# A change to a kernel

A Trainium2 kernel in raw Bass. Each change is traced through the code before it is run; then its result is given, and at the end why.

## The inputs

From the reference program:

~~~python
D_MODEL = 1024
BATCH = 1
SEQ = 256
DEPTH = 2
CHUNK = 64
N_MIXERS = 2
N_CONV_LAYERS = (DEPTH + 1) // 2
N_MLA_LAYERS = DEPTH // 2
D_FF = 2816
FFN_RES_WEIGHT = 0.5
CONV_WIDTH = 31
N_HEADS = 8
QK_NOPE = 128
QK_ROPE = 64
V_HEAD = 128
Q_LORA = 512
KV_LORA = 256
ROPE_THETA = 10000.0
Q_BLOCK = 128
RMS_EPS = 1e-6
POS_OFFSET_MAX = 65536
DEPTH_2 = 1
GRID_W = 64
CTX_LEN = 256
HG_HEADS = 4
HG_DK = 128
HG_DV = 128
HG_KEY = HG_HEADS * HG_DK
HG_VAL = HG_HEADS * HG_DV
HG_CHUNK = 64
ATT_HEADS = 8
ATT_KV_HEADS = 2
ATT_HEAD_DIM = 64
ATT_GROUPS = ATT_HEADS // ATT_KV_HEADS
ATT_Q = ATT_HEADS * ATT_HEAD_DIM
ATT_KV = ATT_KV_HEADS * ATT_HEAD_DIM
ROPE_AXIS_DIM = ATT_HEAD_DIM // 2
N_EXPERTS = 16
EC_CAPACITY_FACTOR = 2
EXPERT_FF = 1024
IN_SPLITS = (HG_KEY, HG_KEY, HG_KEY, HG_VAL, HG_VAL, ATT_Q, ATT_KV, ATT_KV, D_MODEL, D_MODEL)
IN_COLS = 3 * HG_KEY + 2 * HG_VAL + ATT_Q + 2 * ATT_KV + 2 * D_MODEL
N_MOD = 6
NORM_EPS = 1e-6
_drawn_inputs = setup_inputs
def setup_inputs(seed=0):
    out = dict(first_inputs(seed))
    for name, value in second_inputs(seed + 1).items():
        if name != "x":
            out[name + "_2"] = value
    return out
def setup_inputs(seed=0):
    import zlib
    import numpy as np
    out = dict(_drawn_inputs(seed))
    spreads = {}
    factors = {'ffn_norm1': 4.048,
     'mix_norm': 3.57,
     'ffn_norm2': 4.658,
     'conv_norm': 3.602,
     'mla_q_norm': 8.0,
     'mla_kv_norm': 8.0,
     'ctx_2': 4.542,
     'b_mod_2': 3.941,
     'norm2_g_2': 3.02,
     'hg_norm_g_2': 4.694,
     'q_norm_g_2': 8.0,
     'k_norm_g_2': 8.0}
    for name, (base, spread) in spreads.items():
        noise = np.random.default_rng([zlib.crc32(name.encode()), seed]).standard_normal(out[name].shape)
        drawn = base * np.exp(spread * noise) if base else spread * noise
        out[name] = __import__('jax').numpy.asarray(drawn.astype(out[name].dtype))
    for name, factor in factors.items():
        out[name] = (out[name] * factor).astype(out[name].dtype)
    return out
~~~

## The kernel

This version passes the check below. Parts that the changes do not touch are left out, as marked.

~~~python
from contextlib import ExitStack
import numpy as np
import concourse.bass as bass
from concourse import mybir
F32 = mybir.dt.float32
F32R = mybir.dt.float32r
I32 = mybir.dt.int32
U8 = mybir.dt.uint8
BF16 = mybir.dt.bfloat16
ALU = mybir.AluOpType
ACT = mybir.ActivationFunctionType
AX_X = mybir.AxisListType.X
P = 128
# ... lines 14 to 36 left out
EXPERTS, CAP, EFF = 16, 32, 1024
# ... lines 38 to 149 left out
def build(nc, x, positions, ffn_norm1, ffn1_w1, ffn1_w3, ffn1_w2, mix_norm, ffn_norm2, ffn2_w1, ffn2_w3, ffn2_w2,
# ... lines 151 to 162 left out
    with ExitStack() as ctx:
# ... lines 164 to 170 left out
        ps = ctx.enter_context(nc.psum_tensor("banks", [P, 8, 512], F32))
        def banks(first, n):
            return ps[:, first:first + n, :].rearrange("p b c -> p (b c)")
# ... lines 174 to 209 left out
        zero_w = sb("zero_w", [P, 512], BF16)
# ... lines 211 to 277 left out
        cos_t, sin_t, ang, turns, pos_f = (r2.take(T) for _ in range(5))
# ... lines 279 to 406 left out
        x_banks = banks(0, 4).rearrange("p (k t) -> p k t", t=T)
# ... lines 408 to 439 left out
        def _(sp):
# ... lines 441 to 601 left out
            sp.wait_ge(sem("h_seeded"), TT)
# ... lines 603 to 621 left out
        def _(pe):
# ... lines 623 to 638 left out
            for _ in range(WARM_UP):
                mm(banks(7, 1), zero_w[:, 0:P], zero_w[:, :], start=True, stop=True)
# ... lines 641 to 653 left out
            def sum_squares(m, k_tiles, n, bank, first=0, weights=None, at=0):
                per = k_tiles // SQ_PIECES[m]
                for i in range(k_tiles):
# ... lines 657 to 659 left out
                    last = mm(ps[:, bank, 0:n], w, squares[:, first + i, at:at + n],
                              start=(i == 0), stop=(i == k_tiles - 1))
                last.then_inc(sem("sumsq_ready"), 1)
            def keep_warm(n):
                for _ in range(n):
                    mm(banks(6, 1), zero_w[:, 0:P], zero_w[:, :], start=True, stop=True)
            x_in = xn[:, :, T:2 * T]
            def ffn(f):
# ... lines 668 to 674 left out
                def clear(b):
                    if f > 0:
                        pe.wait_ge(sem("h_updated"), 4 * (UPDATES[f] - 1) + b + 1)
                    mm(banks(b, 1), zero_w[:, 0:P], zero_w[:, :], start=True, stop=False, skip_group_check=True)
                def up(n, bank, more, first=False, between=None):
                    for o in range(2):
# ... lines 681 to 683 left out
                        for k in range(KD):
# ... lines 685 to 688 left out
                            last = mm3(ps[:, bank, o * T:o * T + T], n, o, k, lambda part: x_split[:, part, k, :],
                                       start=(k == 0), stop=(k == KD - 1))
                        last.then_inc(half_done, 1)
                def down(n, c, more_slot, more, final=False):
                    pe.wait_ge(sem("hid_split_ready"), steps + c + 1 + more)
                    for o in range(2):
                        wait_split(n, o, more_slot)
                        for d in range(KD):
                            last = mm3(ps[:, d // 2, (d % 2) * T:(d % 2) * T + T], n, o, d,
                                       lambda part: hid_split[:, c % 2, part, o, :],
                                       start=False, stop=False, skip_group_check=True)
                            if final and o == 1 and d in (1, 3, 5):
# ... lines 701 to 721 left out
                down(n0 + 32, FF_STEPS - 1, 0, 0, final=True)
            def split_product(n, bank, first=None):
                for o in range(2):
                    wait_split(n, o)
                    for k in range(KD):
                        if first is not None and o == 0 and k % 2 == 0:
                            wait_x(first, k // 2 + 1)
                        last = mm3(ps[:, bank, o * T:o * T + T], n, o, k, lambda part: x_split[:, part, k, :],
# ... lines 730 to 761 left out
            def mod_product(c, cond, bank):
                for half in range(2):
                    n = MOD_SLOT[c] + half
                    wait_full(pe, n)
                    for j in range(4):
                        last = mm(ps[32 * j:32 * j + 32, bank, :], cond[:, 4 * half + j, :],
                                  slot(n)[:, 512 * j:512 * j + 512], start=(half == 0), stop=(half == 1))
                    done(last)
            def turn_mod(c, rows, bank, column):
                pe.wait_ge(sem("mod_copied"), c + 1)
                for b in range(4):
                    last = mm(ps[:, bank, column + 2 * b:column + 2 * b + 2], rows[:, c % 2, P * b:P * b + P],
# ... lines 774 to 813 left out
            for _ in range(KEEP_WARM):
                mm(banks(5, 1), zero_w[:, 0:P], zero_w[:, :], start=True, stop=True)
# ... lines 816 to 1086 left out
            pe.wait_ge(sem("state_ready"), 1)
            pe.wait_ge(sem("q_dec_ready"), 1)
            for hd in range(HG_HEADS):
                o = ps[:, 2 + hd // 2, (hd % 2) * T:(hd % 2) * T + T]
                for s in range(TT):
                    mm(o, hg_v[:, TT + s, hd * P:hd * P + P], hg_p[:, s, hd, :], start=(s == 0), stop=False)
                for dr in range(2):
                    last = mm(o, state0[:, dr, hd, :], q_dec[:, dr, hd, :], start=False, stop=(dr == 1))
            last.then_inc(sem("pe_mark"), 1)
            pe.wait_ge(sem("mod_taken"), 6)
            mod_product(11, cond_late, 6)
            pe.wait_ge(sem("hg_sq_ready"), 1)
            pe.wait_ge(sem("values_taken"), 1)
            pe.wait_ge(sem("proj_taken"), EARLY + 1)
            for c in range(2):
                last = mm(ps[:, c, :], ones[:, 0:P], o_sq[:, 2 * c:2 * c + 2, :].rearrange("p a t -> p (a t)"),
                          start=True, stop=True)
            last.then_inc(sem("pe_mark"), 1)
            turn_mod(11, mod_rows_end, 6, 0)
            pe.wait_ge(sem("mod_taken"), 7)
            project(EARLY + 1)
            pe.wait_ge(sem("att_ready"), 1)
            pe.wait_ge(sem("small_in"), 16 * 7)
            for k in range(KD):
                last = mm(ps[:, 7, 0:EXPERTS], mod[:, 3 * KD + k, 0:1].to_broadcast([P, P]), router[:, k, :],
                          start=(k == 0), stop=(k == KD - 1))
            last.then_inc(sem("pe_mark"), 1)
            pe.wait_ge(sem("hg_normed"), 1)
            pe.wait_ge(sem("proj_taken"), EARLY + 2)
            def att_scores(i):
                pair, t = i // TT, i % TT
                if i >= 2:
                    pe.wait_ge(sem("att_exp"), 2 * (i - 1))
                for half in range(2):
                    rows = slice(64 * half, 64 * half + 64)
                    last = mm(ps[:, 2 * (i % 2) + half, :], att_qr[rows, pair, t * P:t * P + P], att_kr[rows, pair // 2, :],
                              start=True, stop=True)
                last.then_inc(sem("att_scores"), 1)
            def att_turn(i):
                pe.wait_ge(sem("att_p"), i + 1)
                pe.wait_ge(sem("proj_taken"), EARLY + LATER)
                for half in range(2):
                    if i >= 1:
                        pe.wait_ge(sem("att_pt"), 2 * (i - 1) + half + 1)
                    for b in range(4):
                        last = pe.transpose(ps[:, 6 + half, b * P:b * P + P], att_p[:, i % 2, half, b * P:b * P + P], ident)
                    last.then_inc(sem("att_p_turned"), 1)
            def att_values(i):
                pair, t = i // TT, i % TT
                pe.wait_ge(sem("att_pt"), 2 * i + 2)
                v = slice((pair // 2) * ATT_HD, (pair // 2) * ATT_HD + ATT_HD)
                c = (pair % 2) * T + t * P
                for b in range(4):
                    for half in range(2):
                        last = mm(ps[64 * half:64 * half + 64, 4 + pair // 2, c:c + P], att_v[:, b, v],
                                  att_pt[:, i % 2, half, b, :], start=(b == 0), stop=(b == 3), skip_group_check=True)
                last.then_inc(sem("att_out"), 1)
            for i in range(PAIR_UNITS + 3):
                if i < PAIR_UNITS:
                    att_scores(i)
                if i == 1:
                    pe.wait_ge(sem("router_shift_ready"), 1)
                    project(EARLY + 2)
                if 2 <= i < PAIR_UNITS + 2:
                    att_turn(i - 2)
                if i >= 3:
                    att_values(i - 3)
            pe.wait_ge(sem("att_exp"), 2 * PAIR_UNITS)
            pe.wait_ge(sem("att_pt"), 2 * PAIR_UNITS)
            for br, src in ((0, o_hg), (1, o_att)):
                if br == 1:
                    pe.wait_ge(sem("o_att_ready"), 1)
                for j in range(2):
                    n = FIRST["branch"] + 2 * br + j
                    wait_full(pe, n)
                    if br == 1:
                        pe.wait_ge(sem("branch_taken"), j + 1)
                    for o in range(4):
                        for k in range(4):
                            last = mm(ps[:, 2 * j + o // 2, (o % 2) * T:(o % 2) * T + T],
# ... lines 1167 to 1172 stand in the diff
                    last = mm(ps[:, 2 * t + half, k * P:k * P + P], h[:, 4 * half + k, t * P:t * P + P], ident,
                              start=False, stop=False, skip_group_check=True)
                return last
            def routed(first):
                for k in range(first, first + 4):
                    g = 32 * (k % 4)
                    if k % 2 == 0:
                        pe.wait_ge(sem("h_updated"), 4 * 6 + k // 2 + 1 + (k == KD - 2))
                    last = mm(ps[g:g + 32, 4, 0:T], router_g[:, k, :], h[:, k, :], start=(k < 4), stop=(k >= 4))
                return last
            def row_sums(square, first=False, stop=False):
                for t in range(TT):
                    last = mm(ps[:, 5 + t, 0:1], square[:, t * P:t * P + P], ones[:, 0:1], start=first, stop=stop)
                return last
            for j in range(4):
                n = FIRST["w_out"] + j
                wait_full(pe, n)
                for o in range(2):
                    for k in range(KD):
                        if j == 0 and o == 0 and k % 4 == 0:
                            pe.wait_ge(sem("merged_ready"), k // 4 + 1)
                        last = mm(ps[:, 4 + j, o * T:o * T + T], slot(n)[:, k * 256 + o * P:k * 256 + o * P + P],
                                  merged[:, k, :], start=(k == 0), stop=(k == KD - 1))
                done(last)
                if j == 2:
                    pe.wait_ge(sem("mod_ready"), 4)
                    routed(0)
            pe.wait_ge(sem("h_updated"), 4 * 6 + 3)
            pe.wait_ge(sem("squares_added"), 7)
            row_sums(h_sq[:, 0, 0, :], first=True)
            row_sums(h_sq[:, 0, 1, :])
            routed(4).then_inc(sem("pe_mark"), 1)
            for a in range(2):
                pe.wait_ge(sem("squares_ready"), SQ_ALL + 4 + a)
                last = row_sums(h_sq[:, 3, a, :], stop=(a == 1))
            last.then_inc(sem("pe_mark"), 1)
            pe.wait_ge(sem("route_taken"), 1)
            for t in range(TT):
                last = mm(ps[:, 7, t * EXPERTS:(t + 1) * EXPERTS], route[:, t * P:t * P + P], const("group_sum"),
                          start=True, stop=True)
            last.then_inc(sem("pe_mark"), 1)
            seed(0, 0)
            pe.wait_ge(sem("aff_ready"), 1)
            for t in range(TT):
                last = pe.transpose(ps[0:EXPERTS, 4, t * P:t * P + P], aff[:, t, :], ident)
            last.then_inc(sem("pe_mark"), 1)
            seed(0, 1).then_inc(sem("h_seeded"), 1)
            seed(1, 0)
            seed(1, 1).then_inc(sem("h_seeded"), 1)
            pe.wait_ge(sem("mod_taken"), 7)
            for i in range(4):
                for r in range(4):
                    last = mm(ps[32 * r:32 * r + 32, 7, 4 * i:4 * i + 4],
                              ident.rearrange("p (c i) -> p i c", i=4)[:, i, :], gain_mod[:, 2:4, r:KD:4],
                              start=True, stop=True)
            last.then_inc(sem("pe_mark"), 1)
            pe.wait_ge(sem("std_ready"), len(NORMS) + 1)
            for k in range(KD):
# ... lines 1231 to 1236 stand in the diff
                                    ident[0:EXPERTS, 0:EXPERTS])
            last.then_inc(sem("pe_mark"), 1)
            def gather(k, bank, column):
                o = ps[:, bank, column:column + GROUP * CAP]
                for t in range(TT):
                    w = tok[:, t, :].rearrange("p (j c i) -> p j i c", j=2, i=4)[:, k // 4, k % 4, :]
                    last = mm(o, w, picks[:, t, :], start=(t == 0), stop=(t == TT - 1))
                return last
            def spread(e):
                pe.wait_ge(sem("pick_cur_ready"), e + 1)
                for t in range(TT):
                    for g in (0, 32, 64, 96):
                        last = mm(ps[g:g + 32, 7, T + t * P:T + t * P + P], pick_cur[:, t, :], ident, start=True, stop=True)
                last.then_inc(sem("spread_turned"), 1)
            def gather_pair(j):
                if j >= 2:
                    pe.wait_ge(sem("x_exp_taken"), j - 1)
                for k in (2 * j, 2 * j + 1):
                    last = gather(k, 5 + j % 2, (k % 2) * P)
                last.then_inc(sem("x_exp_product"), 1)
            def gather_group(group):
                pe.wait_ge(sem("pick_ready"), group + 1)
                for k in range(KD):
                    last = gather(k, 4 + k // 4, (k % 4) * P)
                    if k % 4 == 3:
                        last.then_inc(sem("x_exp_product"), 1)
            def take(i):
                pe.wait_ge(tile_full(i), tile_count(i))
                return tiles[i % TILES]
            def expert(e):
# ... lines 1267 to 1272 stand in the diff
                            for q in range(4):
                                last = mm(ps[32 * q:32 * q + 32, 4 + m, 0:256], src(2 * j + k),
                                          w[:, k * D + 256 * q:k * D + 256 * q + 256],
                                          start=(j == 0 and k == 0), stop=(j == 3 and k == 1))
                        else:
                            for half in range(2):
                                g = 32 * (2 * half + k)
                                last = mm(ps[g:g + 32, 6, :], src(2 * j + k),
                                          w[:, k * D + 512 * half:k * D + 512 * half + 512],
                                          start=(j == 0), stop=(j == 3))
                    done(last)
                if e == 0:
                    gather_pair(0)
                    gather_pair(1)
                else:
                    pe.wait_ge(sem("x_exp_taken"), 4 + 2 * group)
                for m in range(2):
                    for j in range(4):
                        if e == 0 and m == 0:
                            pe.wait_ge(sem("x_exp_taken"), j + 1)
                        product(m, j, lambda k: x_exp[:, k, own])
                        if e == 0 and m == 0 and j < 2:
# ... lines 1295 to 1300 stand in the diff
                    for half in range(2):
                        own = ident.rearrange("p (j half s) -> p half j s", half=2, s=CAP)[:, half, :, :]
# ... lines 1303 to 1308 stand in the diff
                        spread(e + 1)
# ... lines 1310 to 1315 stand in the diff
                        rows_ = slice(64 * half, 64 * half + 64)
                        last = mm(ps[:, 2 * t + half, :], spread_cur[rows_, t * P:t * P + P], y_e[rows_, :],
                                  start=False, stop=False, skip_group_check=True)
                    if final:
# ... lines 1320 to 1325 stand in the diff
            for e in range(EXPERTS):
                expert(e)
        @block.scalar
        def _(act):
            fn = act.activation
            act.wait_ge(sem("gains_ready"), 1)
            def square(src, first, n):
                k_tiles = src.shape[1]
                fn(squares[:, first:first + k_tiles, 0:n], src, ACT.Square).then_inc(sem("squares_ready"), 1)
            def square_pieces(before):
                fn(small[:, 28:29], eps_col[:, 0:1], ACT.Sqrt)
                for piece in range(4):
                    act.wait_ge(sem("h_updated"), before + piece + 1)
                    square(h[:, 2 * piece:2 * piece + 2, :], 2 * piece, T)
            def root(m, bank, dim, region=0, n=T, eps=eps_col):
                act.wait_ge(sem("sumsq_ready"), NORM[m])
                fn(std[:, region:region + n], ps[:, bank, 0:n], ACT.Sqrt, bias=eps[:, 0:1],
                   scale=1.0 / dim).then_inc(sem("std_ready"), 1)
            x_in = xn[:, :, T:2 * T]
            def split_hi(n, o, columns=True, more_halves=0, more_full=0):
                q = HALF[n] + o
                if q >= HALF_BUFS:
                    act.wait_ge(half_done, q - HALF_BUFS + 1 + more_halves)
                if o == 0:
                    wait_full(act, n, more_full)
                fn(half_part(n, o, 0), half_slot(n, o, columns), ACT.Copy).then_inc(sem("half_hi"), 1)
            def split_hi_slot(n, columns=True):
                for o in range(2):
                    split_hi(n, o, columns)
            def mod_copy(c, rows, bank):
                wait_done(act, MOD_SLOT[c] + 1)
                if c >= 2 and c != 6:
                    act.wait_ge(sem("mod_turned"), c - 1)
                fn(rows[:, c % 2, :], ps[:, bank, :], ACT.Copy).then_inc(sem("mod_copied"), 1)
            def start_products(n0, gain, updates, norm, bank):
                if n0 not in (FIRST["ffn0"], FIRST["ffn1"]):
                    split_hi_slot(n0)
                if n0 == FIRST["ffn1"]:
                    wait_done(act, FIRST["pw2"] + 3)
                elif n0 - 1 in HALF:
                    wait_done(act, n0 - 2)
                for k in range(KD):
                    if n0 == FIRST["ffn0"]:
                        if k % 2 == 0:
                            act.wait_ge(sem("x_turned"), k // 2 + 1)
                        if k == 4:
                            act.wait_ge(sem("first_half_in"), 16)
                            fn(half_part(n0, 0, 0), half_slot(n0, 0, True), ACT.Copy).then_inc(sem("half_hi"), 1)
                    elif k % 2 == 0:
                        act.wait_ge(sem("h_updated"), 4 * (updates - 1) + k // 2 + 1)
                    src = x_banks[:, k, :] if n0 == FIRST["ffn0"] else h[:, k, :]
                    ins = fn(x_split[:, 0, k, :], src, ACT.Copy, scale=gain[:, k:k + 1])
                    if k % 2 == 1:
                        ins.then_inc(sem("x_hi"), 1)
                if n0 == FIRST["ffn0"]:
                    wait_full(act, n0)
                    split_hi(n0, 1)
                split_hi(n0 + 1, 0)
                if n0 == FIRST["ffn0"]:
                    act.wait_ge(sem("h_loaded"), 4)
                square(h[:, :, :], 0, T)
                split_hi(n0 + 1, 1)
                if n0 == FIRST["ffn1"]:
                    mod_copy(5, mod_rows_late, 5)
                if n0 != FIRST["pw1"]:
                    split_hi(n0 + 2, 0)
                root(norm, bank, D)
            def ffn(f, gain):
                n0 = FIRST[f"ffn{f}"]
                steps = FF_STEPS * f
                start_products(n0, gain, UPDATES[f], f"ffn{f}", 7)
                def gate(c, more):
                    act.wait_ge(sem("gate_scaled"), steps + c + 1 + more)
                    fn(silu_gate[:, c % 2, :], silu_gate[:, c % 2, :], ACT.Silu).then_inc(sem("silu_ready"), 1)
                def hidden_hi(c, more):
                    act.wait_ge(sem("hidden_ready"), steps + c + 1 + more)
                    fn(hid_split[:, c % 2, 0, :, :], hidden[:, c % 2, :, :], ACT.Copy).then_inc(sem("hid_hi"), 1)
                def chunk(j, i, last=False):
                    n = n0 + 2 + 3 * j
                    split_hi(n, 1, True, 12 * i, 16 * i)
# ... lines 1406 to 1465 left out
            ctx_rows = banks(0, 4).rearrange("p (k t) -> p k t", t=T)
# ... lines 1467 to 1535 left out
            def take_keys(j):
                wait_done(act, FIRST["ukv"] + j)
                fn(k_nope[:, 4 * j:4 * j + 4, :].rearrange("p a t -> p (a t)"), banks(UKV_KEYS, 2), ACT.Copy)
# ... lines 1539 to 1663 left out
            fn(key_dec_t.rearrange("p d s c -> p (d s c)"), banks(0, 4), ACT.Copy).then_inc(sem("key_dec_t_ready"), 1)
            act.wait_ge(sem("pe_mark"), PE_MARK["att_sumsq"])
            fn(att_rinv, banks(4, 4), ACT.Ln, bias=eps_col[:, 0:1], scale=1.0 / ATT_HD).then_inc(sem("att_log"), 1)
# ... lines 1667 to 1669 left out
            fn(state0.rearrange("p d h v -> p (d h v)"), banks(2, 2), ACT.Copy).then_inc(sem("state_ready"), 1)
# ... lines 1671 to 1677 left out
            fn(o_sq.rearrange("p a t -> p (a t)"), banks(2, 2), ACT.Square).then_inc(sem("hg_sq_ready"), 1)
# ... lines 1679 to 1681 left out
            fn(o_flat, banks(0, 2), ACT.Ln, bias=eps_col[:, 0:1], scale=1.0 / P).then_inc(sem("hg_log"), 1)
# ... lines 1683 to 1710 left out
            fn(o_att.rearrange("p a t -> p (a t)"), banks(4, 2), ACT.Copy).then_inc(sem("o_att_ready"), 1)
# ... lines 1712 to 1725 left out
            for t in range(TT):
                act.wait_ge(sem("h_seeded"), t + 1)
                fn(tok[:, t, :], banks(2 * t, 2), ACT.Copy, scale=h_rinv[:, t:t + 1]).then_inc(sem("rows_copied"), 1)
# ... lines 1729 to 1745 left out
            for e in range(EXPERTS):
                final = e == EXPERTS - 1
# ... lines 1748 to 1752 left out
                if e % GROUP == GROUP - 1 and not final:
# ... lines 1754 to 1760 left out
                if not final:
# ... lines 1762 to 1764 left out
            for t in range(TT):
                act.wait_ge(sem("moe_out"), t + 1)
                fn(xn_flat[:, t * D:t * D + D], banks(2 * t, 2), ACT.Square,
# ... lines 1768 to 1772 left out
        def _(dve):
# ... lines 1774 to 1780 left out
            dve.memset(zero_w[:, :], 0.0).then_inc(sem("zero_set"), 1)
# ... lines 1782 to 1849 left out
            def ffn(f, after_slot=None, after=None, rows=x_split):
# ... lines 1851 to 1862 left out
                def scaled(c, dst, bank):
                    return dve.tensor_tensor(dst, ps[:, bank + c % 2, :].rearrange("p (k t) -> p k t", t=T), scale, ALU.mult)
# ... lines 1865 to 2026 left out
            def mod_take(first, n, bank, column):
                dve.wait_ge(sem("mod_turned"), first + n)
                row = ROWS_B["b_mod_2"] + 4 * first
                return dve.tensor_tensor(mod[:, 4 * first:4 * (first + n), :],
                                         ps[:, bank, column:column + 8 * n].rearrange("p (f c) -> p f c", c=2),
# ... lines 2032 to 2059 left out
            latent_ps = banks(0, 3).rearrange("p (k t) -> p k t", t=T)
# ... lines 2061 to 2111 left out
            turned = banks(ROPE_BANK, 3)[:, 0:5 * T].rearrange("p (a t) -> p a t", t=T)
# ... lines 2113 to 2234 left out
            def decayed(r_):
# ... lines 2236 to 2247 left out
                kf_l, _ = halves(key_f[:, :, T:2 * T], h_)
                _, kb_r = halves(key_b[:, :, T:2 * T], h_)
# ... lines 2250 to 2316 left out
            step(dve.tensor_tensor(sq[:, 0:4, :], banks(4, 2).rearrange("p (a t) -> p a t", t=T), sin_q, ALU.mult))
            step(dve.tensor_tensor(sq[:, 4:6, :], banks(7, 1).rearrange("p (a t) -> p a t", t=T), sin_k, ALU.mult))
# ... lines 2319 to 2349 left out
            for br, gate in ((0, gate_a), (1, gate_b)):
                for j in range(2):
                    wait_done(dve, FIRST["branch"] + 2 * br + j)
                    o = (merged if br == 0 else gate_b)[:, 4 * j:4 * j + 4, :]
                    dve.tensor_tensor(o, banks(2 * j, 2).rearrange("p (a t) -> p a t", t=T), gate[:, 4 * j:4 * j + 4, :],
# ... lines 2355 to 2461 left out
~~~

## The check

Each version is built for the chip and then run in the instruction-level simulator with its race detector on. The run must end, and the outputs must be finite and agree with the reference within bounds. A version can fail by a data race, a semaphore race, a deadlock, NaN or inf, wrong values, a read of memory that it has not written, or a refusal by the build. The simulator fills memory that was never written with NaN and refuses most reads of bytes that still belong to an earlier tile. The race detector takes semaphore waits and drains, with what follows from them, as order. Queue order serves between TensorE's matmuls and transposes, except in the row-tile case below; on another engine it does not order a compute instruction's write after an earlier compute instruction's read, whatever the distance. It also counts as data races, when nothing orders them, two engines on one PSUM bank and 32-partition quadrant, reads included; two matmuls from different row tiles of one tiling mode into one bank and quadrant; and two Pool instructions in which different Q7 cores both read or both write the same 16 partitions, the cores being counted from each operand's start partition. A wait on an engine's compute instruction covers its earlier compute instructions. Most reads of SBUF or PSUM bytes last written under another tensor's name are refused, padding included.

## Change 1, to the kernel above

~~~diff
--- before.py
+++ after.py
@@ -1167,6 +1167,9 @@
                                       slot(n)[:, k * 512 + o * P:k * 512 + o * P + P], src[:, k, :],
                                       start=(k == 0), stop=(k == 3))
                     done(last)
+            def awake(n):
+                for _ in range(n):
+                    mm(banks(3, 1), zero_w[:, 0:P], zero_w[:, :], start=False, stop=False, skip_group_check=True)
             def seed(t, half):
                 mm(banks(2 * t + half, 1), zero_w[:, 0:P], zero_w[:, :], start=True, stop=False, skip_group_check=True)
                 for k in range(4):
@@ -1231,6 +1234,7 @@
                 last = mm(ps[64 * (k // 4):64 * (k // 4) + 64, 5, (k % 4) * P:(k % 4) * P + P],
                           mod[:, 5 * KD + k, 0:1].to_broadcast([P, 64]), ident, start=True, stop=True)
             last.then_inc(sem("pe_mark"), 1)
+            awake(4)
             pe.wait_ge(sem("slots_chosen"), 1)
             for t in range(TT):
                 last = pe.transpose(ps[:, 6, t * EXPERTS:(t + 1) * EXPERTS], slot_t[0:EXPERTS, t * P:t * P + P],
@@ -1267,6 +1271,8 @@
                 group, own = e // GROUP, slice((e % GROUP) * CAP, (e % GROUP) * CAP + CAP)
                 final = e == EXPERTS - 1
                 def product(m, j, src):
+                    if final and m == 1 and j >= 2:
+                        awake(8)
                     w = take(12 * e + 4 * m + j)
                     for k in range(2):
                         if m < 2:
@@ -1295,6 +1301,8 @@
                             gather_pair(2 + j)
                     if e == 0 and m == 0:
                         spread(0)
+                if final:
+                    awake(2)
                 pe.wait_ge(sem("hid_ready"), e + 1)
                 pe.wait_ge(sem("spread_cur_ready"), e + 1)
                 for k in range(4):
@@ -1303,6 +1311,8 @@
                         last = mm(ps[64 * half:64 * half + 64, 7, 64 * k:64 * k + 64],
                                   hid_e.rearrange("p (c i) -> p i c", i=4)[:, k, :], own, start=True, stop=True)
                 last.then_inc(sem("hid_turned"), 1)
+                if final:
+                    awake(2)
                 pe.wait_ge(sem("hid_t_ready"), e + 1)
                 for j in range(4):
                     if j == 2 and not final:
@@ -1310,6 +1320,8 @@
                         if e % GROUP == GROUP - 1:
                             gather_group(group + 1)
                     product(2, j, lambda k: hid_t[:, k, :])
+                if final:
+                    awake(2)
                 pe.wait_ge(sem("y_ready"), e + 1)
                 for t in range(TT):
                     for half in range(2):
@@ -1320,6 +1332,7 @@
                         last.then_inc(sem("moe_out"), 1)
                 if not final:
                     last.then_inc(sem("spread_free"), 1)
+            awake(4)
             pe.wait_ge(sem("pick_ready"), 1)
             pe.wait_ge(sem("rows_copied"), TT)
             pe.wait_ge(sem("gate_rows_ready"), 1)
~~~

### Trace

1. The diff, hunk by hunk.
- Hunk 1 adds `awake(n)`: n matmuls of `zero_w[:, 0:P]` by `zero_w[:, :]` into `banks(3, 1)`, with `start=False, stop=False`.
- Hunk 2 adds `awake(4)` between a `pe_mark` increment and `pe.wait_ge(sem("slots_chosen"), 1)`.
- Hunk 3 adds `awake(8)` in `product` for the final expert, m == 1, j = 2 and 3.
- Hunk 4 adds `awake(2)` before `hid_ready` in the final expert.
- Hunk 5 adds `awake(2)` before `hid_t_ready` in the final expert.
- Hunk 6 adds `awake(2)` before `y_ready` in the final expert.
- Hunk 7 adds `awake(4)` after the body of `expert` and before the waits on `pick_ready` 1 and `rows_copied` TT.
- No semaphore, shape of an existing access, or buffer is changed.

2. Legality of the operands. `zero_w` is `[P, 512]` BF16, so the stationary operand is 128 by 128 and the moving operand is 128 by 512. The output is 512 fp32 values, 2048 bytes, exactly one bank. `dve.memset(zero_w[:, :], 0.0)` writes the operand, and `keep_warm` and `seed` already read it by the same name. The added matmul is legal.

3. Values. What does bank 3 hold? `seed(1, 1)` writes `banks(2 * 1 + 1, 1)`, which is bank 3, with `start=True` over all 512 columns and 128 partitions, then adds the turned `h` on top with `start=False`. The Trainium skill's PSUM page says that a matmul without the first flag adds where the written bit is set and overwrites where it is clear. After the seed the bits of bank 3 are set in all four quadrants. Each `awake` matmul adds 0.0, so the finite sum stays. Does anything clear those bits later? The printed matmuls with `start=True` after it go to banks 4 to 7: the transpose to bank 4, gains to 7, the broadcast to 5, slots to 6, gathers to 4, 5 and 6, spread to 7, products to 4, 5 and 6, the turned `hid_e` to 7. None names bank 3. The values close well.

4. Who else touches bank 3 while the new matmuls can run? ScalarE has this loop:
`act.wait_ge(sem("h_seeded"), t + 1)` and `fn(tok[:, t, :], banks(2 * t, 2), ACT.Copy, scale=h_rinv[:, t:t + 1]).then_inc(sem("rows_copied"), 1)`.
For t = 0 it reads banks 0 and 1. For t = 1 it reads banks 2 and 3, all 128 partitions, after `h_seeded` reaches 2. Then `rows_copied` becomes 2. At the end, `banks(2 * t, 2)` is read again behind `moe_out` t + 1.

5. Order on the TensorE side for hunk 2. The stream is `seed(1, 1).then_inc(sem("h_seeded"), 1)`, which brings `h_seeded` to 2, then `mod_taken` 7, sixteen small matmuls into bank 7, `std_ready` at `len(NORMS) + 1`, eight broadcast matmuls into bank 5, `pe_mark`, and now `awake(4)`. So the copy of t = 1 is released before the awake matmuls are issued, and only a wait can put them after its end.

6. Does `mod_taken` 7 supply that wait? The same value was already waited on before `project(EARLY + 1)`, long before `seed(1, 1)`. It cannot cover a copy that needs `h_seeded` 2.

7. Does `std_ready` at `len(NORMS) + 1` supply it? `root` increments this semaphore from ScalarE square roots, one per norm, and the extra increment fits the row sums in `ps[:, 5 + t, 0:1]`: the wait stands right before the matmuls that overwrite bank 5, so it guards the read of those sums. The copy's scale is `h_rinv`, the reciprocal root per row, which must be produced from that standard deviation before the copy can start. The increment therefore falls before the copy on ScalarE. A wait on a compute instruction covers its engine's earlier compute instructions, not later ones. The producing line is among those left out (1712 to 1725), so its exact place is inferred from the use of `h_rinv` and the bank 5 guard. On that reading the wait does not order the copy.

8. Could an earlier wait cover it by another road? `aff_ready` 1 is waited on before `h_seeded` is incremented at all, so it precedes the copies. After `seed(1, 1)` only the two waits of steps 6 and 7 remain before hunk 2. `slots_chosen` stands after the new matmuls, and `rows_copied` TT, the one wait that names the copy, is later still.

9. Is the overlap real in time? The t = 1 copy takes 1024 elements per partition on ScalarE at about one per 1.2 GHz cycle, so about a microsecond, after the t = 0 copy of similar length. TensorE needs sixteen tiny and eight 128-column matmuls before the awake ones, likewise on the order of a microsecond. The accesses can meet. The PSUM page says TensorE writing and ScalarE reading one bank and quadrant at once is a collision that the hardware does not arbitrate. Even without overlap, nothing orders the write against the read.

10. Hunk 7. Its `awake(4)` stands directly before `pe.wait_ge(sem("rows_copied"), TT)`. It adds `slots_chosen` as an earlier wait. Whether that choice implies the copies is not printed. This is the same conflict on bank 3 unless that hidden chain covers it; the finding of step 7 does not depend on it.

11. Hunks 3 to 6. These run at e = 15, after `rows_copied` TT has been waited on, so the first copies are over. The final ScalarE read of banks 2 and 3 waits for `moe_out` 2, which is incremented by matmuls of t = 1 issued after every awake matmul. TensorE matmuls complete in program order, so that read is covered. The awake matmuls use 128 rows, while the `spread_cur[rows_, ...]` matmuls use 64-row tiles, so they are not two row tiles of one tiling mode. Counts: 8 + 8 + 2 + 2 + 2 = 22 harmless additions of zero.

12. Deadlock or semaphore faults: no wait or increment is added or moved, so no cycle or new semaphore race arises.

13. Weighing. The values stay right, the build has nothing to refuse, and the last-expert additions are ordered. The `awake(4)` of hunk 2 writes bank 3 while the ScalarE copy of banks 2 and 3 into `tok[:, 1, :]` is released by `h_seeded` 2 and awaited only later through `rows_copied`. The forecast is a data race on PSUM bank 3, met first at hunk 2 and possibly again at hunk 7. The remaining doubt is the left-out ScalarE lines around `std_ready`.

Verdict before the run: it fails with a data race (chance of passing: 7 in 100).

### Result

The version failed with a data race.

~~~text
PsumBankConflict: PSUM bank conflict (core 0): PE WRITE(banks) and the earlier Activation READ(banks) both use PSUM bank 3, partitions 0-31, and nothing orders them: the earlier instruction is Activation instruction #734 and engine PE is only synchronized with Activation instructions through #732.
Prior Instruction I-9678 : ACT Activation wait:S[h_seeded]>=2 out=[dt.float32@tok_set+1024:[[2048, 128], [1, 1024]]] in=[dt.float32@banks_set+1024:[[4096, 128], [1, 1024]], 0, dt.float32@small_set+27:[[64, 128], [1, 1]], 0] func=ActivationFunctionType.Copy  update:S[rows_copied]++1
Current Instruction I-6412 :  PE Matmult out=[dt.float32@banks_set+1536:[[4096, 128], [1, 512]]] in=[dt.bfloat16@zero_w_set:[[512, 128], [1, 512]], dt.bfloat16@zero_w_set:[[512, 128], [1, 128]]] start_tensor_calc=False stop_tensor_calc=False tile_size=(128, 128) tile_position=(0, 0) 
~~~

## Trying a fix

Steps 4 to 9 found it: the bank 3 write of `awake` meets Activation #734, the t = 1 copy released by `h_seeded` 2, while PE is synchronized only through #732. Waiting for `rows_copied` at TT before the first `awake(4)` covers the later calls too.

~~~diff
--- before.py
+++ after.py
@@ -1235,4 +1235,5 @@
                           mod[:, 5 * KD + k, 0:1].to_broadcast([P, 64]), ident, start=True, stop=True)
             last.then_inc(sem("pe_mark"), 1)
+            pe.wait_ge(sem("rows_copied"), TT)
             awake(4)
             pe.wait_ge(sem("slots_chosen"), 1)
~~~

The second copy's increment then precedes every `awake` write on bank 3, at both `awake(4)` calls and in the last expert. The new risk is a deadlock if the copies needed TensorE work issued after this wait. Both `h_seeded` increments are already issued, and `h_rinv` likely comes from the already awaited `std_ready`, so that risk is small. A further reader of bank 3 in left-out lines remains possible. Chance of passing: 88 in 100.

The patched version passed the check.

The run passed, which confirms that the earlier wait orders both `awake(4)` calls behind the copies and does not deadlock; the patched version was not run on a chip. The patch cures the fault. It gives up filler while the copies run, and the transposes after `slots_chosen` now wait for them too. The try guessed at left-out lines for `h_rinv`. The hunks were not tested one by one.

## Why change 1 failed

The rule, from the check and the PSUM page, is that two engines may not use one bank and quadrant unordered, reads included. Before the change, no printed matmul wrote bank 3 between `seed(1, 1)` and the wait on `rows_copied` at TT. On a chip the overlap would harm: the PSUM page measured a TensorE write against a ScalarE read raising `PSUM_COLLISION` and corrupting reads; that a zero addend does not avoid this is inferred. It needs overlap in time, which was not run on a chip.

The trace in hindsight. Steps 4 to 8 decided it. Step 7 rested on left-out lines; the message bears out its conclusion that the copy was not covered. Step 3 is false where it lists, among matmuls after `seed(1, 1)`, "the transpose to bank 4": the `aff` transposes are issued before `seed(0, 1)`. Step 10 is false in "directly before `pe.wait_ge(sem("rows_copied"), TT)`": the wait on `pick_ready` 1 lies between. Neither alters the finding. Whether step 10's second conflict existed in the failing version stays unsettled; in the patched version the earlier wait covers that call.

To carry over. When filler matmuls are added to keep TensorE busy, list every other engine's accesses, reads and writes, to the target PSUM bank and quadrants, and find the waits that order each one before or after the filler; adding zero protects the values but not the bank.
